# A change to a kernel

A Trainium2 kernel in raw Bass. Each change is traced through the code before it is run; then its result is given, and at the end why.

## The inputs

From the reference program:

~~~python
D_MODEL = 1024
BATCH = 1
SEQ = 256
DEPTH = 2
GRID_W = 64
CTX_LEN = 256
N_MIXERS = 2
N_ATTN_LAYERS = (DEPTH + 1) // 2
N_HGRN_LAYERS = DEPTH // 2
EPS = 1e-6
HEAD_DIM = 64
N_HEADS = D_MODEL // HEAD_DIM
N_KV_HEADS = 4
GROUP = N_HEADS // N_KV_HEADS
WINDOW = 128
BLOCK = 128
ROPE_THETA = 10000.0
ATTN_IN_W = (N_HEADS + 2 * N_KV_HEADS) * HEAD_DIM
HG_EXPAND = 128
HG_HEADS = D_MODEL // HG_EXPAND
HG_DK = HG_EXPAND
HG_DV = D_MODEL // HG_HEADS
HG_DF = HG_HEADS * HG_DK
HG_CHUNK = 32
HG_SPLITS = [HG_DF, 2 * HG_DF, 3 * HG_DF, 3 * HG_DF + D_MODEL]
HG_IN_W = 3 * HG_DF + 2 * D_MODEL
D_FF = 2816
CONV_W = 3
SWA_HEADS = 8
SWA_KV_HEADS = 2
SWA_HEAD_DIM = 64
SWA_WINDOW = 128
SWA_BLOCK = 128
GLA_HEADS = 4
GLA_DK = D_MODEL // 2 // GLA_HEADS
GLA_DV = D_MODEL // GLA_HEADS
GLA_GATE_RANK = 16
GLA_TAU = 16.0
GLA_CHUNK = 64
SWA_Q_W = SWA_HEADS * SWA_HEAD_DIM
SWA_KV_W = SWA_KV_HEADS * SWA_HEAD_DIM
GLA_K_W = GLA_HEADS * GLA_DK
GLA_V_W = GLA_HEADS * GLA_DV
def setup_inputs(seed=0):
    out = dict(first_inputs(seed))
    for name, value in second_inputs(seed + 1).items():
        if name != "x":
            out[name + "_2"] = value
    return out
def setup_inputs(seed=0):
    import zlib
    import numpy as np
    out = dict(_drawn_inputs(seed))
    spreads = {}
    factors = {'norm1_g': 3.311,
     'attn_q_gain': 8.0,
     'attn_k_gain': 8.0,
     'attn_sink': 8.0,
     'hgrn_o_gain': 4.027,
     'hgrn_lb_logits': 4.58,
     'ffn_conv_b': 7.127,
     'ffn1_norm_2': 4.309,
     'mix_norm_2': 3.1,
     'swa_q_norm_2': 8.0,
     'swa_k_norm_2': 8.0,
     'swa_sinks_2': 58.551,
     'gla_gate_bias_2': 3.032,
     'gla_out_norm_2': 6.448,
     'ffn2_norm_2': 5.189}
    for name, (base, spread) in spreads.items():
        noise = np.random.default_rng([zlib.crc32(name.encode()), seed]).standard_normal(out[name].shape)
        drawn = base * np.exp(spread * noise) if base else spread * noise
        out[name] = __import__('jax').numpy.asarray(drawn.astype(out[name].dtype))
    for name, factor in factors.items():
        out[name] = (out[name] * factor).astype(out[name].dtype)
    return out
~~~

## The kernel

This version passes the check below. Parts that the changes do not touch are left out, as marked.

~~~python
import math
from contextlib import ExitStack
import numpy as np
import concourse.bass as bass
from concourse import mybir
F32 = mybir.dt.float32
F32R = mybir.dt.float32r
ALU = mybir.AluOpType
ACT = mybir.ActivationFunctionType
AX_X = mybir.AxisListType.X
P = 128
D = 1024
KD = D // P
T = 256
TT = T // P
FF = 2816
KF = FF // P
HALF = KF // 2
EPS = 1e-6
HD = 64
NEG = -1.0e30
SCALE = HD ** -0.5
LEVELS = [1, 2, 4, 8, 16, 32, 64]
NL = len(LEVELS) + 1
HG_HEADS = 8
GLA_HEADS = 4
GLA_TAU = 16.0
GLA_RANK = 16
X, C = 0, 1
RAW, RING = 4, 4
SLAB = HALF * P
AHEAD = RING
ADA_FIRST, ADA_QKV, ADA_ATT = 8, 24, 16
VEC = {}
# ... lines 35 to 43 left out
VEC_W = _at
CON = {}
# ... lines 46 to 53 left out
CON_W = _at
CON_EARLY = CON["both"][0]
PAIRS = [(j, 4 + j) for j in range(4)] + [(8 + j, 12 + j) for j in range(4)]
SWA_PAIRS = [(j, 4 + j) for j in range(4)]
def plan():
    slabs, panels, start, ada = [], [], {}, []
    def add_ada(count):
        for n in range(len(ada), len(ada) + count):
            ada.append(len(panels))
            panels.append((f"ada{n // 24}", 2 * (n % 24), 2, None, D))
# ... lines 64 to 76 left out
    def ffn(phase, up, down):
        add(phase, up, 0, 2 * KF, D)
        add(phase + "_down", down, 0, 2 * KD, SLAB)
# ... lines 80 to 103 left out
    def tiles(w):
        k, n = w.shape
        return w.reshape(k // P, P, n // P, P).transpose(2, 1, 0, 3).reshape(n // P, P, k)
    def token_major(w):
        n = w.shape[1]
        return w.reshape(2, 4, P, n // 256, 256).transpose(3, 0, 2, 1, 4).reshape(2 * (n // 256), P, D)
    def down(w):
        return w.reshape(2, HALF, P, KD, P).transpose(3, 0, 2, 1, 4).reshape(2 * KD, P, SLAB)
    def pairs(first, second):
        return np.stack([first, second], 1).reshape(-1, P, first.shape[-1])
    def cat(*parts):
        return np.ascontiguousarray(np.concatenate(parts, 0))
# ... lines 116 to 138 left out
        qa, ka, va, qb, kb, vb, rb, lr, ga, gb = (w[:, i:j] for i, j in zip(cut[:-1], cut[1:]))
# ... lines 140 to 154 left out
    def put(name, value):
        at, width = VEC[name]
        vec[:value.shape[0], at:at + width] = value.reshape(value.shape[0], -1)
    def cols(v):
        return np.moveaxis(v.reshape(*v.shape[:-1], -1, P), -1, 0)
    def twice(v):
        return np.moveaxis(np.concatenate([v, v], -1), -1, 0)
    def rows(v):
        return np.broadcast_to(v.reshape(1, -1), (P, v.size))
# ... lines 164 to 190 left out
    def put(name, value):
        at, width = CON[name]
        con[:, at:at + width] = value.reshape(P, width)
# ... lines 194 to 221 left out
CONVS = {"ffn0_x": 0, "ffn0_c": 1, "ffn1": 2}
def tile_plan(start, n_slabs):
    freed, first, count = [], {}, {"v": 0, "a": 0}
    def add(phase, who):
        first.setdefault(phase, len(freed))
        for w in who:
            count[w] += 1
            freed.append((w, count[w]))
# ... lines 230 to 247 left out
def build(nc, dram, out):
    slabs, panels, start, ada = plan()
    freed, first_tile = tile_plan(start, len(slabs))
    with ExitStack() as ctx:
        scopes = [ctx]
        def sb(name, shape, dt=F32):
            return scopes[-1].enter_context(nc.sbuf_tensor(name, shape, dt))
        def sem(name):
            return ctx.enter_context(nc.semaphore(name))
        raw = [sb(f"raw{n}", [P, 2, SLAB]) for n in range(RAW)]
        w_hi = [sb(f"w_hi{n}", [P, SLAB], F32R) for n in range(RING)]
        w_lo = [sb(f"w_lo{n}", [P, SLAB], F32R) for n in range(RING)]
        res = [sb("res_x", [P, KD, T]), sb("res_c", [P, KD, T])]
        h_hi = sb("h_hi", [P, KD, T], F32R)
        h_lo = sb("h_lo", [P, KD, T], F32R)
        h_fp = sb("h_fp", [P, KD, T])
# ... lines 264 to 267 left out
        WIDE = ADA_QKV - 2
        c_wide = sb("c_wide", [P, KD, 2 * WIDE + 2])
        lb = sb("lb", [P, 4, KD])
# ... lines 271 to 275 left out
        gate = [sb(f"gate{n}", [P, T]) for n in range(2)]
        prod = [sb(f"prod{n}", [P, T]) for n in range(2)]
        def V(name, *shape):
            at, width = VEC[name]
            v = vec[:, at:at + width]
            return v if not shape else v.rearrange(shape[0], **shape[1])
        def K(name, cols=None):
            at, width = CON[name]
            return con[:, at:at + (cols or width)]
# ... lines 285 to 289 left out
        psum = [ctx.enter_context(nc.psum_tensor(f"bank{n}", [P, 512], F32)) for n in range(8)]
        NORM, ADA, SUMS, TURN = 4, 5, 6, 7
# ... lines 292 to 297 left out
        lo_ready = sem("lo_ready")
        slab_used = sem("slab_used")
        freed_v = sem("freed_v")
        freed_a = sem("freed_a")
# ... lines 302 to 322 left out
        def freed_by(o):
            who, n = freed[o]
            return (freed_v if who == "v" else freed_a), n
# ... lines 326 to 337 left out
        def split_hi(act, k, i=0):
            if k >= len(slabs):
                return
            p, place, width = slabs[k]
            if place == 0:
                act.wait_ge(raw_ready[p % RAW], 16 * (p // RAW + 1) + i * 16)
            if k >= RING:
                act.wait_ge(slab_used, k - RING + 1 + i * 8)
            act.activation(w_hi[k % RING][:, 0:width], raw[p % RAW][:, place, 0:width], ACT.Copy)\
                .then_inc(hi_ready, 1)
        def split_lo(dve, k, i=0):
            if k >= len(slabs):
                return
            p, place, width = slabs[k]
            dve.wait_ge(hi_ready, k + 1 + i * 8)
            dve.tensor_tensor(w_lo[k % RING][:, 0:width], raw[p % RAW][:, place, 0:width],
                              w_hi[k % RING][:, 0:width], ALU.subtract).then_inc(lo_ready, 1)
        def three(pe, out_ap, a_hi, a_lo, b_hi, b_lo, start, stop):
            pe.matmul(out_ap, a_hi, b_hi, start=start, stop=False)
            pe.matmul(out_ap, a_hi, b_lo, start=False, stop=False)
            return pe.matmul(out_ap, a_lo, b_hi, start=False, stop=stop)
        def multiply(pe, k, o, hi, lo, blocks=KD, first=True, last=True, k0=0, i=0, lap=4, norm=None):
            pe.wait_ge(lo_ready, k + 1 + i * lap)
            bank = psum[o % 4][:, 0:T]
            for b in range(blocks):
                w = slice(b * P, (b + 1) * P)
                if norm is not None:
                    pe.wait_ge(h_ready, KD * norm + b + 1)
                mm = three(pe, bank, w_hi[k % RING][:, w], w_lo[k % RING][:, w], hi[:, k0 + b, :], lo[:, k0 + b, :],
                           first and b == 0, last and b == blocks - 1)
            mm.then_inc(slab_used, 1)
        def bank_free(pe, o):
            if o >= 4:
                pe.wait_ge(*freed_by(o - 4))
        def multiply_tokens(pe, k, o, part, groups=4, width=256, norm=None):
            pe.wait_ge(lo_ready, k + 1)
            for t in range(TT):
                for b in range(groups):
# ... lines 376 to 384 left out
        ADA_PARTS = [(0, ADA_FIRST), (ADA_FIRST, ADA_QKV), (ADA_FIRST + ADA_QKV, ADA_ATT)]
        ADA_BANK = [psum[ADA], psum[ADA], psum[3]]
# ... lines 387 to 398 left out
        def ada_turn_pe(pe, part):
            rows = ADA_PARTS[part][1]
            pe.wait_ge(ada_rows, part + 1)
            for q in range(4):
                mm = pe.transpose(ADA_BANK[part][:, q * rows:(q + 1) * rows],
                                  conv[q // 2][0:rows, (q % 2) * P:(q % 2 + 1) * P], K("ident")[0:rows, 0:rows])
            mm.then_inc(ada_turned, 1)
# ... lines 406 to 427 left out
        def norm_act(act, n, t, base_freed, shift, s_before, mod_parts=None):
            act.wait_ge(eps_set, 1)
            act.activation(warm[:], eps[:], ACT.Sqrt)
            if n:
                act.wait_ge(h_ready, KD * n)
            for k in range(KD):
                if base_freed is None:
                    act.wait_ge((x_in, ctx_in)[t], 16)
                else:
                    act.wait_ge(*freed_by(base_freed + k))
                act.activation(h_fp[:, k, :], res[t][:, k, :], ACT.Square).then_inc(sq_ready, 1)
            act.wait_ge(norm_sum, n + 1)
            act.activation(rms[:], psum[NORM][:, 0:T], ACT.Sqrt, bias=eps[:], scale=1.0 / D).then_inc(rms_ready, 1)
            if s_before:
                act.wait_ge(slab_used, s_before)
            if mod_parts:
                act.wait_ge(mod_ready, mod_parts)
            for k in range(KD):
                act.wait_ge(h_fp_ready, KD * n + k + 1)
                if shift is None:
                    act.activation(h_hi[:, k, :], h_fp[:, k, :], ACT.Copy).then_inc(h_hi_ready, 1)
                else:
                    act.activation(h_hi[:, k, :], h_fp[:, k, :], ACT.Identity, bias=shift(k)).then_inc(h_hi_ready, 1)
        def norm_pe(pe, n):
            for k in range(KD):
                pe.wait_ge(sq_ready, KD * n + k + 1)
                mm = pe.matmul(psum[NORM][:, 0:T], K("ones"), h_fp[:, k, :], start=k == 0, stop=k == KD - 1)
            mm.then_inc(norm_sum, 1)
# ... lines 456 to 464 left out
        def norm_lo(dve, n, k, shift):
            dve.wait_ge(h_hi_ready, KD * n + k + 1)
            if shift is None:
                ins = dve.tensor_tensor(h_lo[:, k, :], h_fp[:, k, :], h_hi[:, k, :], ALU.subtract)
            else:
                ins = dve.scalar_tensor_tensor(h_lo[:, k, :], h_fp[:, k, :], shift(k), h_hi[:, k, :],
                                               ALU.add, ALU.subtract)
            ins.then_inc(h_ready, 1)
# ... lines 473 to 530 left out
        def ffn_up(eng, step, phase, n_ffn, conv_layer):
            with eng.Fori(0, 5) as i:
                for j in range(4):
                    step(eng, phase, n_ffn, conv_layer, j, i * 4 + j, i, i)
            for j in range(20, KF):
                step(eng, phase, n_ffn, conv_layer, j, j, None)
        def ffn_down_act(act, phase):
            for j in range(2 * KD):
                split_hi(act, start[phase + "_down"] + j + AHEAD)
        def residual_dve(dve, phase, t, gain, halves=1):
            s0, o0 = start[phase], first_tile[phase]
            for j in range(KD):
                dve.wait_ge(slab_used, s0 + halves * (j + 1))
                dve.scalar_tensor_tensor(res[t][:, j, :], psum[(o0 + j) % 4][:, 0:T], gain(j), res[t][:, j, :],
                                         ALU.mult, ALU.add).then_inc(freed_v, 1)
                for k in range(halves):
                    split_lo(dve, s0 + halves * j + k + AHEAD)
        def linear_pe(pe, phase, hi, lo, ready=None):
            s0, o0 = start[phase], first_tile[phase]
            for j in range(KD):
                bank_free(pe, o0 + j)
                if ready:
                    ready(j)
                multiply(pe, s0 + j, o0 + j, hi, lo)
        def region():
            scopes.append(ExitStack())
        def close():
            scopes.pop().close()
# ... lines 559 to 580 left out
        hg_v = sb("hg_v", [P, TT, D])
        hg_s = res[C][:].rearrange("p h (d v) -> p h d v", d=2)
        hg_sq = sb("hg_sq", [P, T])
        hg_root = sb("hg_root", [P, T])
        hg_o_hi = sb("hg_o_hi", [P, KD, T], F32R)
        hg_o_lo = sb("hg_o_lo", [P, KD, T], F32R)
        hg_sig = [[h_fp[:, 2 * d + n, :] for n in range(2)] for d in range(2)]
        hg_q = [sb(f"hg_q{n}", [P, T]) for n in range(2)]
        hg_g = [sb(f"hg_g{n}", [P, T]) for n in range(2)]
        hg_k = [[sb(f"hg_k{d}{n}", [P, T]) for n in range(2)] for d in range(2)]
        hg_p = [[sb(f"hg_p{d}{n}", [P, T]) for n in range(2)] for d in range(2)]
        hg_r = [sb(f"hg_r{d}", [P, T]) for d in range(2)]
        hg_u = [sb(f"hg_u{n}", [P, T]) for n in range(2)]
        hg_w = [sb(f"hg_w{n}", [P, T]) for n in range(2)]
        hg_a = [sb(f"hg_a{n}", [P, TT, P]) for n in range(2)]
        hg_kt = h_fp[:, 4:6, :].rearrange("p a (b q) -> p (a b) q", q=P)
# ... lines 597 to 645 left out
        ot_hi = sem("ot_hi")
        ot_ready = sem("ot_ready")
        sig_ready = sem("sig_ready")
        f_ready = sem("f_ready")
        decay_b = sem("decay_b")
        decay_f = sem("decay_f")
        kd_ready = sem("kd_ready")
        kd_ready_b = sem("kd_ready_b")
        kt_done = sem("kt_done")
        kt_ready = sem("kt_ready")
        state_done = sem("state_done")
        state_ready = sem("state_ready")
        uw_ready = sem("uw_ready")
        a_done = sem("a_done")
        a_ready = sem("a_ready")
        pv_done = sem("pv_done")
        lin_sq = sem("lin_sq")
# ... lines 663 to 676 left out
        r_set = sem("r_set")
# ... lines 678 to 683 left out
        def nsink_dve(dve, link):
            link(dve.tensor_scalar(nsink[:, 0:16], V("sink"), -1.0, None, ALU.mult))
            link(dve.tensor_scalar(nsink[:, 16:32], V("swa_sink"), -1.0, None, ALU.mult))
# ... lines 687 to 828 left out
        def turn_act(act, hi, tiles, n0):
            for f in range(tiles):
                act.wait_ge(ot_done, n0 + f + 1)
                act.activation(hi[:, f, :], psum[f % 2][:, 0:T], ACT.Copy).then_inc(ot_hi, 1)
        def turn_dve(dve, hi, lo, tiles, n0):
            for f in range(tiles):
                dve.wait_ge(ot_hi, n0 + f + 1)
                dve.tensor_tensor(lo[:, f, :], psum[f % 2][:, 0:T], hi[:, f, :], ALU.subtract).then_inc(ot_ready, 1)
        STEPS = [1, 2, 4, 8, 16, 32, 64, 128]
        NSTEP = len(STEPS)
        done = {"b": 0, "f": 0}
        def decay_step(eng, way, p, r, m, heads=False):
# ... lines 841 to 851 left out
        def decay_f_step(dve, p, r, m, heads=False):
            decay_step(dve, "f", p, r, m, heads)
        def decay_b_step(pool, p, r, m):
            decay_step(pool, "b", p, r, m)
        def values_pe(pe, phase, first_slab, groups, o, norm=None):
            s0 = start[phase] + first_slab
            for g in range(groups):
                bank_free(pe, o + 2 * g)
                bank_free(pe, o + 2 * g + 1)
                for part in range(2):
                    multiply_tokens(pe, s0 + 2 * g + part, o + 2 * g, part, norm=norm if g == 0 else None)
        def values_act(act, phase, first_slab, groups, o, dst):
            s0 = start[phase] + first_slab
            for g in range(groups):
                act.wait_ge(slab_used, s0 + 2 * g + 2)
                for t in range(TT):
                    act.activation(dst[:, t, g * 256:(g + 1) * 256], psum[(o + 2 * g + t) % 4][:, 0:256], ACT.Copy)\
                        .then_inc(freed_a, 1)
                for part in range(2):
                    split_hi(act, s0 + 2 * g + part + AHEAD)
        def hg_forget_act(act, s, o, n, d):
            act.wait_ge(slab_used, s + 1)
            if n >= 2:
                act.wait_ge(f_ready, n - 1)
            act.activation(hg_sig[d][n % 2], psum[o % 4][:, 0:T], ACT.Sigmoid).then_inc(freed_a, 1)
        def hgc_pe(pe):
            phase = "hg_c"
            s0, o0 = start[phase], first_tile[phase]
            values_pe(pe, phase, 0, 4, o0, norm=4)
            for h in range(HG_HEADS + 1):
                if h < HG_HEADS:
                    for d in range(2):
                        k = 8 + 2 * h + d
                        bank_free(pe, o0 + k)
                        multiply(pe, s0 + k, o0 + k, h_hi, h_lo)
                if h >= 1:
                    g = h - 1
                    pe.wait_ge(kd_ready, g + 1)
                    pe.wait_ge(kd_ready_b, g + 1)
                    if g:
                        pe.wait_ge(kt_ready, g)
                    for d in range(2):
                        for t in range(TT):
                            mm = pe.transpose(psum[TURN][:, (2 * d + t) * P:(2 * d + t + 1) * P],
                                              hg_r[d][:, t * P:(t + 1) * P], K("ident"))
                    mm.then_inc(kt_done, 1)
                    pe.wait_ge(kt_ready, g + 1)
                    if g:
                        pe.wait_ge(state_ready, g)
                    for d in range(2):
                        for t in range(TT):
                            mm = pe.matmul(psum[SUMS][:, d * P:(d + 1) * P], hg_kt[:, 2 * d + t, :],
                                           hg_v[:, t, g * P:(g + 1) * P], start=t == 0, stop=t == TT - 1)
                    mm.then_inc(state_done, 1)
        def hgc_act(act):
            phase = "hg_c"
            s0, o0 = start[phase], first_tile[phase]
            values_act(act, phase, 0, 4, o0, hg_v)
            for h in range(HG_HEADS + 1):
                if h < HG_HEADS:
                    for d in range(2):
                        k = 8 + 2 * h + d
                        hg_forget_act(act, s0 + k, o0 + k, h, d)
                        split_hi(act, s0 + k + AHEAD)
                if h >= 1:
                    g = h - 1
                    act.wait_ge(kt_done, g + 1)
                    if g:
                        act.wait_ge(state_done, g)
                    act.activation(hg_kt, psum[TURN][:].rearrange("p (b q) -> p b q", q=P), ACT.Copy)\
                        .then_inc(kt_ready, 1)
                    act.wait_ge(state_done, g + 1)
                    act.activation(hg_s[:, g, :, :], psum[SUMS][:, 0:2 * P].rearrange("p (d v) -> p d v", v=P), ACT.Copy)\
                        .then_inc(state_ready, 1)
        def hg_start_head(dve, link, h, n, o_f, o_b):
            if 2 <= n < HG_HEADS + 2:
                dve.wait_ge(kd_ready_b, min(n - 1, HG_HEADS))
            for d, o in ((0, o_f), (1, o_b)):
                dve.wait_ge(*freed_by(o))
                link(dve.tensor_scalar(hg_p[d][n % 2][:], hg_sig[d][n % 2], lb[:, 3, h:h + 1], lb[:, 2, h:h + 1],
                                       ALU.mult, ALU.add))
                ins = dve.tensor_scalar(hg_k[d][n % 2][:], hg_p[d][n % 2][:], -1.0, 1.0, ALU.mult, ALU.add)
            ins.then_inc(f_ready, 1)
        def hgc_dve(dve, link):
            phase = "hg_c"
            s0, o0 = start[phase], first_tile[phase]
            for k in range(8):
                split_lo(dve, s0 + k + AHEAD)
            for h in range(HG_HEADS):
                k = 8 + 2 * h
                hg_start_head(dve, link, h, h, o0 + k, o0 + k + 1)
                dve.wait_ge(f_ready, h + 1)
                if h:
                    dve.wait_ge(kt_done, h)
                link(dve.memset(hg_r[0][:], 1.0))
                for m in STEPS[:4]:
                    decay_f_step(dve, hg_p[0][h % 2][:], hg_r[0][:], m)
                split_lo(dve, s0 + k + AHEAD)
                for m in STEPS[4:]:
                    decay_f_step(dve, hg_p[0][h % 2][:], hg_r[0][:], m)
                dve.tensor_tensor(hg_r[0][:], hg_r[0][:], hg_k[0][h % 2][:], ALU.mult).then_inc(kd_ready, 1)
                split_lo(dve, s0 + k + 1 + AHEAD)
        def hgc_pool(pool):
            for h in range(HG_HEADS):
                pool.wait_ge(f_ready, h + 1)
                if h:
                    pool.wait_ge(kt_done, h)
                pool.memset(hg_r[1][:], 1.0).then_inc(r_set, 1)
                pool.wait_ge(r_set, h + 1)
                for m in STEPS:
                    decay_b_step(pool, hg_p[1][h % 2][:], hg_r[1][:], m)
                pool.tensor_tensor(hg_r[1][:], hg_r[1][:], hg_k[1][h % 2][:], ALU.mult).then_inc(kd_ready_b, 1)
        PARTS = [(0, 1), (2, 3), (4, 5, 6), (7, 8, 9)]
        LV = 9
        def hgx_unit_pe(pe, h, l):
            n = HG_HEADS + h
            q = hg_q[n % 2]
            if l < LV:
                a = LV * h + l
                pe.wait_ge(uw_ready, 10 * h + l + 1)
                if l >= 2 or h:
                    pe.wait_ge(a_ready, a - 1)
                for c in range(TT):
                    other = 1 - c if l == 8 else c
                    u = (q if l == 0 else hg_u[l % 2])[:, other * P:(other + 1) * P]
                    mm = pe.matmul(psum[4 + a % 2][:, c * P:(c + 1) * P], hg_w[l % 2][:, c * P:(c + 1) * P], u,
                                   start=True, stop=True)
                mm.then_inc(a_done, 1)
            if 1 <= l:
                a = LV * h + l - 1
                pe.wait_ge(a_ready, a + 1)
                if l == 1 and h:
                    pe.wait_ge(lin_norm, h)
                for c in range(TT):
                    to = 1 - c if l - 1 == 8 else c
                    mm = pe.matmul(psum[SUMS][:, to * P:(to + 1) * P], hg_v[:, c, h * P:(h + 1) * P],
                                   hg_a[a % 2][:, c, :], start=l == 1 and c == 0, stop=False, skip_group_check=True)
                mm.then_inc(pv_done, 1)
            if l == LV:
                pe.wait_ge(uw_ready, 10 * h + 10)
                for d in range(2):
                    mm = pe.matmul(psum[SUMS][:, 0:T], hg_s[:, h, d, :], hg_u[d][:], start=False, stop=d == 1,
                                   skip_group_check=True)
                mm.then_inc(pv_done, 1)
        def hgx_sum_pe(pe, h):
            pe.wait_ge(lin_sq, h + 1)
            if h:
                pe.wait_ge(lin_rms, h)
            pe.matmul(psum[TURN][:, 0:T], K("ones"), hg_sq[:], start=True, stop=True).then_inc(lin_sum, 1)
        def hgx_pe(pe):
            phase = "hg_x"
            s0, o0 = start[phase], first_tile[phase]
            values_pe(pe, phase, 0, 4, o0, norm=5)
            for h in range(HG_HEADS + 1):
                for part in range(4):
                    if h < HG_HEADS:
                        k = 8 + 4 * h + part
                        bank_free(pe, o0 + k)
                        multiply(pe, s0 + k, o0 + k, h_hi, h_lo)
                    if h >= 2 and part == 0:
                        hgx_sum_pe(pe, h - 2)
                    if h >= 1:
                        if h == 1 and part == 0:
                            pe.wait_ge(*freed_by(o0 + 7))
                            pe.wait_ge(state_ready, HG_HEADS)
                        for l in PARTS[part]:
                            hgx_unit_pe(pe, h - 1, l)
            hgx_sum_pe(pe, HG_HEADS - 1)
        def hgx_unit_dve(dve, link, h, l):
            n = HG_HEADS + h
            q, kf, kb = hg_q[n % 2], hg_k[0][n % 2], hg_k[1][n % 2]
            pf, pb, rf, rb = hg_p[0][n % 2], hg_p[1][n % 2], hg_r[0], hg_r[1]
            if l == 0:
                dve.wait_ge(*freed_by(first_tile["hg_x"] + 8 + 4 * h + 3))
                if h == 0:
                    dve.wait_ge(kt_done, HG_HEADS)
                if h:
                    dve.wait_ge(pv_done, 10 * h)
                link(dve.memset(rf[:], 1.0))
                dve.tensor_tensor(hg_w[0][:], kf[:], kb[:], ALU.add).then_inc(uw_ready, 1)
            else:
                if l >= 2:
                    decay_f_step(dve, pf[:], rf[:], STEPS[l - 2])
                    dve.wait_ge(decay_b, 2 * (NSTEP * (HG_HEADS + h) + l - 1))
                if l == 1:
                    dve.wait_ge(r_set, HG_HEADS + h + 1)
                if l >= 2:
                    dve.wait_ge(a_done, LV * h + l - 1)
                if l == LV:
                    dve.wait_ge(a_done, LV * h + LV)
                    dve.tensor_tensor(hg_u[0][:], q[:], pf[:], ALU.mult)
                    dve.tensor_tensor(hg_u[1][:], q[:], pb[:], ALU.mult).then_inc(uw_ready, 1)
                else:
                    m = STEPS[l - 1]
                    def half(x, c):
                        return x[:].rearrange("p (b c m) -> p b c m", c=2, m=m)[:, :, c, :]
                    u, w = hg_u[l % 2], hg_w[l % 2]
                    dve.tensor_tensor(half(u, 1), half(q, 1), half(pf, 1), ALU.mult)
                    dve.tensor_tensor(half(u, 0), half(q, 0), half(pb, 0), ALU.mult)
                    dve.tensor_tensor(half(w, 0), half(kf, 0), half(rf, 0), ALU.mult)
                    dve.tensor_tensor(half(w, 1), half(kb, 1), half(rb, 1), ALU.mult).then_inc(uw_ready, 1)
            if l >= 1:
                a = LV * h + l - 1
                dve.wait_ge(a_done, a + 1)
                if a >= 2:
                    dve.wait_ge(pv_done, 10 * ((a - 2) // LV) + (a - 2) % LV + 1)
                at = psum[4 + a % 2][:, 0:T].rearrange("p (c t) -> p c t", t=P)
                if l - 1 == 8:
                    ins = dve.tensor_copy(hg_a[a % 2][:], at)
                else:
                    mask = K("both")[:, (l - 1) * P:l * P].unsqueeze(1).to_broadcast([P, TT, P])
                    ins = dve.tensor_tensor(hg_a[a % 2][:], at, mask, ALU.mult)
                ins.then_inc(a_ready, 1)
        def hgx_out_dve(dve, link, h):
            n = HG_HEADS + h
            dve.wait_ge(lin_rms, h + 1)
            link(dve.reciprocal(rstd[:], hg_root[:]))
            dve.scalar_tensor_tensor(conv[0][:], psum[SUMS][:, 0:T], V("o_gain"), rstd[:], ALU.mult, ALU.mult)\
                .then_inc(lin_norm, 1)
            dve.wait_ge(lin_norm, h + 1)
            dve.tensor_tensor(prod[0][:], conv[0][:], hg_g[n % 2][:], ALU.mult).then_inc(lin_gated, 1)
            dve.wait_ge(lin_hi, h + 1)
            dve.tensor_tensor(hg_o_lo[:, h, :], prod[0][:], hg_o_hi[:, h, :], ALU.subtract).then_inc(lin_ready, 1)
        def hgx_dve(dve, link):
            phase = "hg_x"
            s0, o0 = start[phase], first_tile[phase]
            dve.wait_ge(con_in, 32)
            for k in range(8):
                split_lo(dve, s0 + k + AHEAD)
            for h in range(HG_HEADS + 1):
                n = HG_HEADS + h
                for part in range(4):
                    if h >= 1:
                        if part == 0 and h >= 2:
                            hgx_out_dve(dve, link, h - 2)
                        for l in PARTS[part]:
                            hgx_unit_dve(dve, link, h - 1, l)
                    if h < HG_HEADS:
                        k = 8 + 4 * h + part
                        split_lo(dve, s0 + k + AHEAD)
                        if part == 3:
                            hg_start_head(dve, link, h, n, o0 + k - 3, o0 + k - 2)
            hgx_out_dve(dve, link, HG_HEADS - 1)
        def hgx_act(act):
            phase = "hg_x"
            s0, o0 = start[phase], first_tile[phase]
            act.wait_ge(state_done, HG_HEADS)
            values_act(act, phase, 0, 4, o0, hg_v)
            for h in range(HG_HEADS + 1):
                n = HG_HEADS + h
                if h < HG_HEADS:
                    for part in range(4):
                        k = 8 + 4 * h + part
                        if part < 2:
                            hg_forget_act(act, s0 + k, o0 + k, n, part)
                        else:
                            act.wait_ge(slab_used, s0 + k + 1)
                            if h >= 2:
                                act.wait_ge(pv_done, 10 * (h - 1))
                                act.wait_ge(lin_gated, h - 1)
                            dst = hg_q if part == 2 else hg_g
                            act.activation(dst[n % 2][:], psum[(o0 + k) % 4][:, 0:T], ACT.Silu).then_inc(freed_a, 1)
                        if h >= 2 and part == 0:
                            hgx_out_act(act, h - 2)
                        split_hi(act, s0 + k + AHEAD)
                if h == HG_HEADS:
                    hgx_out_act(act, h - 2)
                    hgx_out_act(act, h - 1)
        def hgx_out_act(act, h):
            act.wait_ge(pv_done, 10 * h + 10)
            act.activation(hg_sq[:], psum[SUMS][:, 0:T], ACT.Square).then_inc(lin_sq, 1)
            act.wait_ge(lin_sum, h + 1)
            act.activation(hg_root[:], psum[TURN][:, 0:T], ACT.Sqrt, bias=eps[:], scale=1.0 / P).then_inc(lin_rms, 1)
            act.wait_ge(lin_gated, h + 1)
            act.activation(hg_o_hi[:, h, :], prod[0][:], ACT.Copy).then_inc(lin_hi, 1)
        def hgx_pool(pool):
            for h in range(HG_HEADS):
                n = HG_HEADS + h
                pool.wait_ge(f_ready, n + 1)
                if h == 0:
                    pool.wait_ge(kt_done, HG_HEADS)
                else:
                    pool.wait_ge(pv_done, 10 * h)
                pool.memset(hg_r[1][:], 1.0).then_inc(r_set, 1)
                pool.wait_ge(r_set, n + 1)
                for l in range(2, 10):
                    pool.wait_ge(uw_ready, 10 * h + l)
                    decay_b_step(pool, hg_p[1][n % 2][:], hg_r[1][:], STEPS[l - 2])
        UG = 17
        DG = 15
        UNITS_G = [(l, c) for l in range(8) for c in range(TT)] + [(8, 0)]
# ... lines 1143 to 1223 left out
        def gla_root(act, n, h):
            v = HG_HEADS + GLA_HEADS * n + h
            act.wait_ge(lin_sum, v + 1)
            if h >= 2:
                act.wait_ge(lin_norm, HG_HEADS + 2 * GLA_HEADS * n + 2 * (h - 1))
            act.activation(gate[h % 2][:], psum[SUMS][:, 0:T], ACT.Sqrt, bias=eps[:], scale=1.0 / (2 * P))\
                .then_inc(lin_rms, 1)
# ... lines 1231 to 1395 left out
        ATT = [att_units(X), att_units(C)]
        SWA = [swa_units(0), swa_units(1)]
        N_ATT, N_SWA = len(ATT[0]), len(SWA[0])
        def att_dst(t):
            return lambda m: att_q[t][:, m, :] if m < KD else att_k[:, m - KD, t * T:(t + 1) * T]
        def swa_dst(m):
            return swa_q[:, m, :]
        def shift(layer, norm, t):
            return lambda k: mod[:, layer, 8 * (3 * norm) + k, t:t + 1]
        def scale(layer, norm, t):
            return lambda k: mod_g[:, layer, norm, t, k:k + 1]
        def branch(layer, norm, t):
            return lambda k: mod[:, layer, 8 * (3 * norm + 2) + k, t:t + 1]
        def gains(name, n):
            return lambda k: V(name)[:, KD * n + k:KD * n + k + 1]
# ... lines 1411 to 1430 left out
        def _(pool):
            hgc_pool(pool)
            hgx_pool(pool)
            for n in range(2):
                gla_pool(pool, n)
# ... lines 1436 to 1490 left out
        def _(act):
# ... lines 1492 to 1513 left out
                ffn_down_act(act, phase)
            norm_act(act, 4, C, first_tile["ffn0_c_down"], shift(1, 0, C), start["hg_c"])
            hgc_act(act)
            act.wait_ge(f_ready, HG_HEADS)
            norm_act(act, 5, X, first_tile["ffn0_x_down"], shift(1, 0, X), start["hg_x"])
            hgx_act(act)
            for k in range(KD):
# ... lines 1521 to 1546 left out
            def link(ins):
                steps[0] += 1
                ins.then_inc(v_step, 1)
                dve.wait_ge(v_step, steps[0])
# ... lines 1551 to 1631 left out
def kernel(**inputs):
# ... lines 1633 to 1639 left out
    for name, a in host.items():
        sent[f"in_{name}"] = a
        dram[name] = nc.dram_tensor(f"in_{name}", a.shape, _mybir.dt.from_np(a.dtype), kind="ExternalInput").ap()
    out = nc.dram_tensor("out", (P, KD, T), F32, kind="ExternalOutput").ap()
# ... lines 1644 to 1648 left out
~~~

## The check

Each version is built for the chip and then run in the instruction-level simulator with its race detector on. The run must end, and the outputs must be finite and agree with the reference within bounds. A version can fail by a data race, a semaphore race, a deadlock, NaN or inf, wrong values, a read of memory that it has not written, or a refusal by the build. The simulator fills memory that was never written with NaN and refuses most reads of bytes that still belong to an earlier tile. The race detector takes semaphore waits and drains, with what follows from them, as order. Queue order serves between TensorE's matmuls and transposes, except in the row-tile case below; on another engine it does not order a compute instruction's write after an earlier compute instruction's read, whatever the distance. It also counts as data races, when nothing orders them, two engines on one PSUM bank and 32-partition quadrant, reads included; two matmuls from different row tiles of one tiling mode into one bank and quadrant; and two Pool instructions in which different Q7 cores both read or both write the same 16 partitions, the cores being counted from each operand's start partition. A wait on an engine's compute instruction covers its earlier compute instructions. Most reads of SBUF or PSUM bytes last written under another tensor's name are refused, padding included.

## Change 1, to the kernel above

~~~diff
--- before.py
+++ after.py
@@ -366,6 +366,15 @@
                 mm = three(pe, bank, w_hi[k % RING][:, w], w_lo[k % RING][:, w], hi[:, k0 + b, :], lo[:, k0 + b, :],
                            first and b == 0, last and b == blocks - 1)
             mm.then_inc(slab_used, 1)
+        def multiply_half(pe, k, o, hi, lo, half):
+            if half == 0:
+                pe.wait_ge(lo_ready, k + 1)
+            for b in range(half * KD // 2, (half + 1) * KD // 2):
+                w = slice(b * P, (b + 1) * P)
+                mm = three(pe, psum[o % 4][:, 0:T], w_hi[k % RING][:, w], w_lo[k % RING][:, w], hi[:, b, :], lo[:, b, :],
+                           b == 0, b == KD - 1)
+            if half:
+                mm.then_inc(slab_used, 1)
         def bank_free(pe, o):
             if o >= 4:
                 pe.wait_ge(*freed_by(o - 4))
@@ -584,7 +593,6 @@
         hg_root = sb("hg_root", [P, T])
         hg_o_hi = sb("hg_o_hi", [P, KD, T], F32R)
         hg_o_lo = sb("hg_o_lo", [P, KD, T], F32R)
-        hg_sig = [[h_fp[:, 2 * d + n, :] for n in range(2)] for d in range(2)]
         hg_q = [sb(f"hg_q{n}", [P, T]) for n in range(2)]
         hg_g = [sb(f"hg_g{n}", [P, T]) for n in range(2)]
         hg_k = [[sb(f"hg_k{d}{n}", [P, T]) for n in range(2)] for d in range(2)]
@@ -646,6 +654,7 @@
         ot_hi = sem("ot_hi")
         ot_ready = sem("ot_ready")
         sig_ready = sem("sig_ready")
+        p_set = sem("p_set")
         f_ready = sem("f_ready")
         decay_b = sem("decay_b")
         decay_f = sem("decay_f")
@@ -656,6 +665,7 @@
         state_done = sem("state_done")
         state_ready = sem("state_ready")
         uw_ready = sem("uw_ready")
+        uw_ready_b = sem("uw_ready_b")
         a_done = sem("a_done")
         a_ready = sem("a_ready")
         pv_done = sem("pv_done")
@@ -869,69 +879,72 @@
                         .then_inc(freed_a, 1)
                 for part in range(2):
                     split_hi(act, s0 + 2 * g + part + AHEAD)
+        def hg_decays(d, n):
+            return gate[d] if n < HG_HEADS and n % 2 else hg_r[d]
         def hg_forget_act(act, s, o, n, d):
+            h, u = n % HG_HEADS, 2 * n + d
             act.wait_ge(slab_used, s + 1)
-            if n >= 2:
-                act.wait_ge(f_ready, n - 1)
-            act.activation(hg_sig[d][n % 2], psum[o % 4][:, 0:T], ACT.Sigmoid).then_inc(freed_a, 1)
+            if 2 <= n < HG_HEADS + 2:
+                act.wait_ge((kd_ready, kd_ready_b)[d], n - 1)
+            elif n >= 2:
+                act.wait_ge(pv_done, 10 * (h - 1))
+            p = hg_p[d][n % 2]
+            act.activation(p[:], psum[o % 4][:, 0:T], ACT.Sigmoid).then_inc(freed_a, 1)
+            act.wait_ge(*freed_by(o))
+            act.activation(p[:], p[:], ACT.Identity, scale=lb[:, 3, h:h + 1], bias=lb[:, 2, h:h + 1]).then_inc(p_set, 1)
+            act.wait_ge(p_set, u + 1)
+            act.activation(hg_k[d][n % 2][:], p[:], ACT.Identity, scale=-1.0, bias=1.0).then_inc(f_ready, 1)
         def hgc_pe(pe):
             phase = "hg_c"
             s0, o0 = start[phase], first_tile[phase]
             values_pe(pe, phase, 0, 4, o0, norm=4)
             for h in range(HG_HEADS + 1):
-                if h < HG_HEADS:
-                    for d in range(2):
+                g = h - 1
+                for d in range(2):
+                    if h < HG_HEADS:
                         k = 8 + 2 * h + d
                         bank_free(pe, o0 + k)
                         multiply(pe, s0 + k, o0 + k, h_hi, h_lo)
-                if h >= 1:
-                    g = h - 1
-                    pe.wait_ge(kd_ready, g + 1)
-                    pe.wait_ge(kd_ready_b, g + 1)
-                    if g:
-                        pe.wait_ge(kt_ready, g)
-                    for d in range(2):
-                        for t in range(TT):
-                            mm = pe.transpose(psum[TURN][:, (2 * d + t) * P:(2 * d + t + 1) * P],
-                                              hg_r[d][:, t * P:(t + 1) * P], K("ident"))
-                    mm.then_inc(kt_done, 1)
-                    pe.wait_ge(kt_ready, g + 1)
-                    if g:
-                        pe.wait_ge(state_ready, g)
-                    for d in range(2):
-                        for t in range(TT):
-                            mm = pe.matmul(psum[SUMS][:, d * P:(d + 1) * P], hg_kt[:, 2 * d + t, :],
-                                           hg_v[:, t, g * P:(g + 1) * P], start=t == 0, stop=t == TT - 1)
-                    mm.then_inc(state_done, 1)
+                    if h >= 1 and d == 0:
+                        pe.wait_ge(kd_ready, g + 1)
+                        pe.wait_ge(kd_ready_b, g + 1)
+                        if g:
+                            pe.wait_ge(kt_ready, g)
+                        for way in range(2):
+                            for t in range(TT):
+                                mm = pe.transpose(psum[TURN][:, (2 * way + t) * P:(2 * way + t + 1) * P],
+                                                  hg_decays(way, g)[:, t * P:(t + 1) * P], K("ident"))
+                        mm.then_inc(kt_done, 1)
+                    if h >= 1 and d == 1:
+                        pe.wait_ge(kt_ready, g + 1)
+                        if g:
+                            pe.wait_ge(state_ready, g)
+                        for way in range(2):
+                            for t in range(TT):
+                                mm = pe.matmul(psum[SUMS][:, way * P:(way + 1) * P], hg_kt[:, 2 * way + t, :],
+                                               hg_v[:, t, g * P:(g + 1) * P], start=t == 0, stop=t == TT - 1)
+                        mm.then_inc(state_done, 1)
         def hgc_act(act):
             phase = "hg_c"
             s0, o0 = start[phase], first_tile[phase]
             values_act(act, phase, 0, 4, o0, hg_v)
             for h in range(HG_HEADS + 1):
-                if h < HG_HEADS:
-                    for d in range(2):
+                g = h - 1
+                for d in range(2):
+                    if h < HG_HEADS:
                         k = 8 + 2 * h + d
                         hg_forget_act(act, s0 + k, o0 + k, h, d)
                         split_hi(act, s0 + k + AHEAD)
-                if h >= 1:
-                    g = h - 1
-                    act.wait_ge(kt_done, g + 1)
-                    if g:
-                        act.wait_ge(state_done, g)
-                    act.activation(hg_kt, psum[TURN][:].rearrange("p (b q) -> p b q", q=P), ACT.Copy)\
-                        .then_inc(kt_ready, 1)
-                    act.wait_ge(state_done, g + 1)
-                    act.activation(hg_s[:, g, :, :], psum[SUMS][:, 0:2 * P].rearrange("p (d v) -> p d v", v=P), ACT.Copy)\
-                        .then_inc(state_ready, 1)
-        def hg_start_head(dve, link, h, n, o_f, o_b):
-            if 2 <= n < HG_HEADS + 2:
-                dve.wait_ge(kd_ready_b, min(n - 1, HG_HEADS))
-            for d, o in ((0, o_f), (1, o_b)):
-                dve.wait_ge(*freed_by(o))
-                link(dve.tensor_scalar(hg_p[d][n % 2][:], hg_sig[d][n % 2], lb[:, 3, h:h + 1], lb[:, 2, h:h + 1],
-                                       ALU.mult, ALU.add))
-                ins = dve.tensor_scalar(hg_k[d][n % 2][:], hg_p[d][n % 2][:], -1.0, 1.0, ALU.mult, ALU.add)
-            ins.then_inc(f_ready, 1)
+                    if h >= 1 and d == 0:
+                        act.wait_ge(kt_done, g + 1)
+                        if g:
+                            act.wait_ge(state_done, g)
+                        act.activation(hg_kt, psum[TURN][:].rearrange("p (b q) -> p b q", q=P), ACT.Copy)\
+                            .then_inc(kt_ready, 1)
+                    if h >= 1 and d == 1:
+                        act.wait_ge(state_done, g + 1)
+                        act.activation(hg_s[:, g, :, :], psum[SUMS][:, 0:2 * P].rearrange("p (d v) -> p d v", v=P),
+                                       ACT.Copy).then_inc(state_ready, 1)
         def hgc_dve(dve, link):
             phase = "hg_c"
             s0, o0 = start[phase], first_tile[phase]
@@ -939,29 +952,30 @@
                 split_lo(dve, s0 + k + AHEAD)
             for h in range(HG_HEADS):
                 k = 8 + 2 * h
-                hg_start_head(dve, link, h, h, o0 + k, o0 + k + 1)
-                dve.wait_ge(f_ready, h + 1)
-                if h:
-                    dve.wait_ge(kt_done, h)
-                link(dve.memset(hg_r[0][:], 1.0))
+                p, decays = hg_p[0][h % 2][:], hg_decays(0, h)[:]
+                if h >= 2:
+                    dve.wait_ge(kt_done, h - 1)
+                dve.wait_ge(f_ready, 2 * h + 1)
+                link(dve.memset(decays, 1.0))
                 for m in STEPS[:4]:
-                    decay_f_step(dve, hg_p[0][h % 2][:], hg_r[0][:], m)
+                    decay_f_step(dve, p, decays, m)
                 split_lo(dve, s0 + k + AHEAD)
                 for m in STEPS[4:]:
-                    decay_f_step(dve, hg_p[0][h % 2][:], hg_r[0][:], m)
-                dve.tensor_tensor(hg_r[0][:], hg_r[0][:], hg_k[0][h % 2][:], ALU.mult).then_inc(kd_ready, 1)
+                    decay_f_step(dve, p, decays, m)
+                dve.tensor_tensor(decays, decays, hg_k[0][h % 2][:], ALU.mult).then_inc(kd_ready, 1)
                 split_lo(dve, s0 + k + 1 + AHEAD)
         def hgc_pool(pool):
             for h in range(HG_HEADS):
-                pool.wait_ge(f_ready, h + 1)
-                if h:
-                    pool.wait_ge(kt_done, h)
-                pool.memset(hg_r[1][:], 1.0).then_inc(r_set, 1)
+                decays = hg_decays(1, h)[:]
+                if h >= 2:
+                    pool.wait_ge(kt_done, h - 1)
+                pool.wait_ge(f_ready, 2 * h + 2)
+                pool.memset(decays, 1.0).then_inc(r_set, 1)
                 pool.wait_ge(r_set, h + 1)
                 for m in STEPS:
-                    decay_b_step(pool, hg_p[1][h % 2][:], hg_r[1][:], m)
-                pool.tensor_tensor(hg_r[1][:], hg_r[1][:], hg_k[1][h % 2][:], ALU.mult).then_inc(kd_ready_b, 1)
-        PARTS = [(0, 1), (2, 3), (4, 5, 6), (7, 8, 9)]
+                    decay_b_step(pool, hg_p[1][h % 2][:], decays, m)
+                pool.tensor_tensor(decays, decays, hg_k[1][h % 2][:], ALU.mult).then_inc(kd_ready_b, 1)
+        HALVES = [(0,), (1,), (2,), (3, 4), (5,), (6,), (7, 8), (9,)]
         LV = 9
         def hgx_unit_pe(pe, h, l):
             n = HG_HEADS + h
@@ -969,6 +983,8 @@
             if l < LV:
                 a = LV * h + l
                 pe.wait_ge(uw_ready, 10 * h + l + 1)
+                if l:
+                    pe.wait_ge(uw_ready_b, LV * h + l)
                 if l >= 2 or h:
                     pe.wait_ge(a_ready, a - 1)
                 for c in range(TT):
@@ -989,6 +1005,7 @@
                 mm.then_inc(pv_done, 1)
             if l == LV:
                 pe.wait_ge(uw_ready, 10 * h + 10)
+                pe.wait_ge(uw_ready_b, LV * h + LV)
                 for d in range(2):
                     mm = pe.matmul(psum[SUMS][:, 0:T], hg_s[:, h, d, :], hg_u[d][:], start=False, stop=d == 1,
                                    skip_group_check=True)
@@ -1003,26 +1020,30 @@
             s0, o0 = start[phase], first_tile[phase]
             values_pe(pe, phase, 0, 4, o0, norm=5)
             for h in range(HG_HEADS + 1):
-                for part in range(4):
+                for step in range(8):
                     if h < HG_HEADS:
-                        k = 8 + 4 * h + part
-                        bank_free(pe, o0 + k)
-                        multiply(pe, s0 + k, o0 + k, h_hi, h_lo)
-                    if h >= 2 and part == 0:
+                        k = 8 + 4 * h + step // 2
+                        if step % 2 == 0:
+                            bank_free(pe, o0 + k)
+                        multiply_half(pe, s0 + k, o0 + k, h_hi, h_lo, step % 2)
+                    if h >= 2 and step == 0:
                         hgx_sum_pe(pe, h - 2)
                     if h >= 1:
-                        if h == 1 and part == 0:
+                        if h == 1 and step == 0:
                             pe.wait_ge(*freed_by(o0 + 7))
                             pe.wait_ge(state_ready, HG_HEADS)
-                        for l in PARTS[part]:
+                        for l in HALVES[step]:
                             hgx_unit_pe(pe, h - 1, l)
             hgx_sum_pe(pe, HG_HEADS - 1)
+        def half(x, l, side):
+            return x[:].rearrange("p (b c m) -> p b c m", c=2, m=STEPS[l - 1])[:, :, side, :]
         def hgx_unit_dve(dve, link, h, l):
             n = HG_HEADS + h
             q, kf, kb = hg_q[n % 2], hg_k[0][n % 2], hg_k[1][n % 2]
-            pf, pb, rf, rb = hg_p[0][n % 2], hg_p[1][n % 2], hg_r[0], hg_r[1]
+            pf, rf = hg_p[0][n % 2], hg_r[0]
             if l == 0:
                 dve.wait_ge(*freed_by(first_tile["hg_x"] + 8 + 4 * h + 3))
+                dve.wait_ge(f_ready, 2 * n + 2)
                 if h == 0:
                     dve.wait_ge(kt_done, HG_HEADS)
                 if h:
@@ -1032,24 +1053,15 @@
             else:
                 if l >= 2:
                     decay_f_step(dve, pf[:], rf[:], STEPS[l - 2])
-                    dve.wait_ge(decay_b, 2 * (NSTEP * (HG_HEADS + h) + l - 1))
-                if l == 1:
-                    dve.wait_ge(r_set, HG_HEADS + h + 1)
                 if l >= 2:
                     dve.wait_ge(a_done, LV * h + l - 1)
                 if l == LV:
                     dve.wait_ge(a_done, LV * h + LV)
-                    dve.tensor_tensor(hg_u[0][:], q[:], pf[:], ALU.mult)
-                    dve.tensor_tensor(hg_u[1][:], q[:], pb[:], ALU.mult).then_inc(uw_ready, 1)
+                    dve.tensor_tensor(hg_u[0][:], q[:], pf[:], ALU.mult).then_inc(uw_ready, 1)
                 else:
-                    m = STEPS[l - 1]
-                    def half(x, c):
-                        return x[:].rearrange("p (b c m) -> p b c m", c=2, m=m)[:, :, c, :]
                     u, w = hg_u[l % 2], hg_w[l % 2]
-                    dve.tensor_tensor(half(u, 1), half(q, 1), half(pf, 1), ALU.mult)
-                    dve.tensor_tensor(half(u, 0), half(q, 0), half(pb, 0), ALU.mult)
-                    dve.tensor_tensor(half(w, 0), half(kf, 0), half(rf, 0), ALU.mult)
-                    dve.tensor_tensor(half(w, 1), half(kb, 1), half(rb, 1), ALU.mult).then_inc(uw_ready, 1)
+                    dve.tensor_tensor(half(u, l, 1), half(q, l, 1), half(pf, l, 1), ALU.mult)
+                    dve.tensor_tensor(half(w, l, 0), half(kf, l, 0), half(rf, l, 0), ALU.mult).then_inc(uw_ready, 1)
             if l >= 1:
                 a = LV * h + l - 1
                 dve.wait_ge(a_done, a + 1)
@@ -1076,21 +1088,17 @@
             phase = "hg_x"
             s0, o0 = start[phase], first_tile[phase]
             dve.wait_ge(con_in, 32)
-            for k in range(8):
+            for k in range(7):
                 split_lo(dve, s0 + k + AHEAD)
             for h in range(HG_HEADS + 1):
-                n = HG_HEADS + h
-                for part in range(4):
+                for step in range(8):
                     if h >= 1:
-                        if part == 0 and h >= 2:
+                        for l in HALVES[step]:
+                            hgx_unit_dve(dve, link, h - 1, l)
+                        if step == 0 and h >= 2:
                             hgx_out_dve(dve, link, h - 2)
-                        for l in PARTS[part]:
-                            hgx_unit_dve(dve, link, h - 1, l)
-                    if h < HG_HEADS:
-                        k = 8 + 4 * h + part
-                        split_lo(dve, s0 + k + AHEAD)
-                        if part == 3:
-                            hg_start_head(dve, link, h, n, o0 + k - 3, o0 + k - 2)
+                    if step % 2 == 0 and 4 * h + step // 2 <= 4 * HG_HEADS:
+                        split_lo(dve, s0 + 7 + 4 * h + step // 2 + AHEAD)
             hgx_out_dve(dve, link, HG_HEADS - 1)
         def hgx_act(act):
             phase = "hg_x"
@@ -1102,6 +1110,8 @@
                 if h < HG_HEADS:
                     for part in range(4):
                         k = 8 + 4 * h + part
+                        if h >= 2 and part == 0:
+                            hgx_out_act(act, h - 2)
                         if part < 2:
                             hg_forget_act(act, s0 + k, o0 + k, n, part)
                         else:
@@ -1111,8 +1121,6 @@
                                 act.wait_ge(lin_gated, h - 1)
                             dst = hg_q if part == 2 else hg_g
                             act.activation(dst[n % 2][:], psum[(o0 + k) % 4][:, 0:T], ACT.Silu).then_inc(freed_a, 1)
-                        if h >= 2 and part == 0:
-                            hgx_out_act(act, h - 2)
                         split_hi(act, s0 + k + AHEAD)
                 if h == HG_HEADS:
                     hgx_out_act(act, h - 2)
@@ -1127,16 +1135,27 @@
         def hgx_pool(pool):
             for h in range(HG_HEADS):
                 n = HG_HEADS + h
-                pool.wait_ge(f_ready, n + 1)
+                q, kb, pb, rb = hg_q[n % 2], hg_k[1][n % 2], hg_p[1][n % 2], hg_r[1]
                 if h == 0:
                     pool.wait_ge(kt_done, HG_HEADS)
                 else:
                     pool.wait_ge(pv_done, 10 * h)
-                pool.memset(hg_r[1][:], 1.0).then_inc(r_set, 1)
+                pool.memset(rb[:], 1.0).then_inc(r_set, 1)
                 pool.wait_ge(r_set, n + 1)
-                for l in range(2, 10):
-                    pool.wait_ge(uw_ready, 10 * h + l)
-                    decay_b_step(pool, hg_p[1][n % 2][:], hg_r[1][:], STEPS[l - 2])
+                pool.wait_ge(f_ready, 2 * n + 2)
+                pool.wait_ge(*freed_by(first_tile["hg_x"] + 8 + 4 * h + 3))
+                for l in range(1, LV + 1):
+                    if l >= 2:
+                        decay_b_step(pool, pb[:], rb[:], STEPS[l - 2])
+                        pool.wait_ge(a_done, LV * h + l - 1)
+                    if l == LV:
+                        pool.wait_ge(a_done, LV * h + LV)
+                        pool.tensor_tensor(hg_u[1][:], q[:], pb[:], ALU.mult).then_inc(uw_ready_b, 1)
+                    else:
+                        u, w = hg_u[l % 2], hg_w[l % 2]
+                        pool.tensor_tensor(half(u, l, 0), half(q, l, 0), half(pb, l, 0), ALU.mult)
+                        pool.tensor_tensor(half(w, l, 1), half(kb, l, 1), half(rb, l, 1), ALU.mult)\
+                            .then_inc(uw_ready_b, 1)
         UG = 17
         DG = 15
         UNITS_G = [(l, c) for l in range(8) for c in range(TT)] + [(8, 0)]
@@ -1514,7 +1533,6 @@
                 ffn_down_act(act, phase)
             norm_act(act, 4, C, first_tile["ffn0_c_down"], shift(1, 0, C), start["hg_c"])
             hgc_act(act)
-            act.wait_ge(f_ready, HG_HEADS)
             norm_act(act, 5, X, first_tile["ffn0_x_down"], shift(1, 0, X), start["hg_x"])
             hgx_act(act)
             for k in range(KD):
~~~

### Trace

1. Hunks in order.
- `multiply_half`: half a slab's matmuls into `psum[o % 4]`; waits `lo_ready`, increments `slab_used` after half 1.
- `hg_sig` (slots 0..3 of `h_fp`) goes; semaphores `p_set` and `uw_ready_b` arrive.
- `hg_decays`: heads alternate `hg_r[d]` and `gate[d]` in hg_c.
- `hg_forget_act`: ACT makes `hg_p` and `hg_k`; `f_ready` now rises by 2 per head.
- `hgc_pe`, `hgc_act`: transposes after d=0, state product after d=1. `hg_start_head` goes.
- `hgc_dve`, `hgc_pool`: new waits and buffers. `PARTS` becomes `HALVES`.
- `hgx_unit_pe`: waits `uw_ready_b`; `hgx_pe` runs in 8 steps.
- `hgx_unit_dve`: backward halves move to `hgx_pool`; `hgx_dve` reorders `split_lo` and `hgx_out_dve`.
- `hgx_act`: `hgx_out_act` moves before the forget work; the `f_ready` wait before norm 5 goes.

2. `hg_forget_act`, order inside ACT. Sigmoid writes `p` and increments `freed_a`; `act.wait_ge(*freed_by(o))` waits for it. The Identity rewrites `p`, and `p_set` has u+1 = 2n+d+1 increments by then (n=0: 1, 2; n=15, d=1: 32). The third activation reads `p` after that wait, writes `hg_k`, and raises `f_ready` to 2n+d+1. Each semaphore has one incrementing engine. No intermediate value is raced.

3. Can ACT overwrite `hg_p` or `hg_k` too early? n=2 waits `kd_ready` or `kd_ready_b` at 1: head 0's final multiply, on the engine that consumed that direction. n=9 waits for 8, so head 7 is done. n=10 (h=2) waits `pv_done` 10: PE's last product of hg_x head 0 followed `uw_ready` 10 and `uw_ready_b` 9, covering DVE and Pool reads of slot 0. n=15 waits 60, covering head 5, the prior user of slot 1. Closed.

4. Who writes `lb` before ACT reads it? The writer is in left-out lines. DVE already read it in hg_c. ACT waits on `h_fp_ready` through norm 4, which covers DVE's earlier work. No printed line exposes it.

5. `gate` as scratch. Could a feed-forward reader still hold it when Pool runs `memset` for h=1? Pool waits `f_ready` 4; ACT got there through `slab_used`, PE through `lo_ready` from DVE after the FFN. Ordered. Reuse: h=2 writes `hg_r` after `kt_done` 1 (head 0 transposed); h=7 writes `gate` after 6 (head 5 transposed). PE reads `hg_decays(way, g)`, the same name. `gla_root` writes `gate` much later.

6. hg_c progress. At h=1 PE multiplies k=10, waits `kd_ready` 1 and `kd_ready_b` 1, transposes; ACT has finished forget (1,0), waits `kt_done` 1, copies, then does forget (1,1) once PE has multiplied k=11. DVE head 1 needs `f_ready` 3, available after (1,0); its second split needs ACT (1,1), which needs only head 0's kd values. Slabs 10 and 11 were split in DVE head -1's place by the eight initial calls (arguments 4..11 relative). At h=8 only g=7 work remains. No cycle.

7. The removed `f_ready` wait guarded sigmoid slots. `norm_act` now overwrites only `hg_kt` among live aliases (slots 4, 5). ACT has already met `act.wait_ge(state_done, g + 1)` with g=7, so PE has finished reading. Closed.

8. `split_lo` count in `hgx_dve`. First loop: offsets 0..6. Then 7+4h+step//2: 7, 8, 9, 10 for h=0, to 39 at h=8, step 0, guarded by `<= 4 * HG_HEADS`. Former offsets 0..39, same order. PE slab 8+4h+p needs offset 4+4h+p, issued three parts earlier. DVE at (h, p) needs ACT's split of part p-1, which needs only PE's multiply through step 2p-1. That multiply stands before the unit of that step, so it closes.

9. Head boundary in hg_x at h=2. DVE unit (1,0) waits for `hg_g` head 1 freed, `f_ready` 20 and `pv_done` 10, then does `hgx_out_dve(0)`. ACT's `hgx_out_act(0)` needs `lin_sum` 1; PE issues that after its first half of k=16, whose slab is split already. PE unit (1,1) waits `lin_norm` 1, which DVE supplies in step 0. At h=8 the last two outputs run with no forget work. No deadlock.

10. `multiply_half` leaves a group open over other matmuls. Blocks 0..3 start it, 4..7 stop it, in bank o%4 (0..3). Units use banks 4, 5 and `SUMS` 6, and `hgx_sum_pe` uses `TURN` 7. The skill (PSUM) clears bits only in the addressed bank, so the partial sum survives. TensorE order keeps half 1 behind half 0's wait.

11. `uw_ready_b` counts. Pool increments at l=1..9: 9h+l. PE l=1 of head 0 waits 1; l=8 waits 8; l=9 waits 9; head 7's last waits 72. DVE's `uw_ready` still rises ten times a head. `hg_u[l%2]` and `hg_w[l%2]` are rewritten by Pool after `a_done` 9h+l-1, so unit l-2 has been read; at l=1 `pv_done` 10h protects them. DVE and Pool write complementary halves; at l=9, `hg_u[0]` and `hg_u[1]`. All operands are in SBUF, legal for Pool.

12. Pool reads of `pb` and `rb`, then the next `decay_b_step`. Is the later write ordered after those reads? The old `pool.wait_ge(uw_ready, 10 * h + l)` is gone, and `a_done` 9h+l-1 does not cover Pool's own last unit. Anything that orders them would be inside `decay_step`, which is left out. DVE has the identical shape in the passing version: `half(w, 0)` reads `rf`, then `decay_f_step` rewrites it through the same helper, with no printed wait covering it. The helper's body is unknown for both ways; no failure follows from printed lines, but the risk remains. Start partitions all equal 0, so no Q7 core mismatch arises.

13. Values: u half 1 = q·pf, u half 0 = q·pb, w half 0 = kf·rf, w half 1 = kb·rb, as before; the forget affine and 1-p match the old formulas.

14. Weighing: deadlock, counts and buffer reuse close on printed lines. The riskiest new access is Pool's rewrite of `hg_p[1]` and `hg_r[1]` after its own reads; its cross-head form closes with `pool.wait_ge(pv_done, 10 * h)`, while the within-head form rests on the shared left-out helper. A pass is forecast, with a data race as the main alternative.

Verdict before the run: it passes the check (chance of passing: 66 in 100).

### Result

The version passed the check.

## Why change 1 passed

A near version deadlocked:

~~~text
DeadlockException: Deadlock detected!
simulate(): machine quiescent with 17 timeline(s) still parked — deadlock:
  Core 0: ACT waits for PE, PE waits for ACT.
  The program has branches, so an instruction said to be still to come may never run.
  Core 0: ACT is stuck at I-16322 (EventSemaphore, just before kernel.py:892): slab_used (Sem110) is 200 and must be >= 201. PE I-6265 (Matmult, kernel.py:358) would add 1, bu
~~~

From that version to this one:

~~~diff
--- before.py
+++ after.py
@@ -1094,8 +1094,8 @@
                 for step in range(8):
                     if h >= 1:
+                        for l in HALVES[step]:
+                            hgx_unit_dve(dve, link, h - 1, l)
                         if step == 0 and h >= 2:
                             hgx_out_dve(dve, link, h - 2)
-                        for l in HALVES[step]:
-                            hgx_unit_dve(dve, link, h - 1, l)
                     if step % 2 == 0 and 4 * h + step // 2 <= 4 * HG_HEADS:
                         split_lo(dve, s0 + 7 + 4 * h + step // 2 + AHEAD)
@@ -1111,4 +1111,6 @@
                     for part in range(4):
                         k = 8 + 4 * h + part
+                        if h >= 2 and part == 0:
+                            hgx_out_act(act, h - 2)
                         if part < 2:
                             hg_forget_act(act, s0 + k, o0 + k, n, part)
@@ -1120,6 +1122,4 @@
                             dst = hg_q if part == 2 else hg_g
                             act.activation(dst[n % 2][:], psum[(o0 + k) % 4][:, 0:T], ACT.Silu).then_inc(freed_a, 1)
-                        if h >= 2 and part == 0:
-                            hgx_out_act(act, h - 2)
                         split_hi(act, s0 + k + AHEAD)
                 if h == HG_HEADS:
~~~

The weakest place is head h=2 of hg_x. PE now runs `multiply_half(..., step % 2)`, so `slab_used` for k=16 rises only at step 1. Between the halves, `if h >= 2 and step == 0:` calls `hgx_sum_pe(pe, h - 2)`, which waits `lin_sq` 1. Only `hgx_out_act(act, 0)` supplies that increment.

This version calls `hgx_out_act(act, h - 2)` before `hg_forget_act`. `lin_sq` therefore comes without the second half. ACT's later wait for `lin_sum` needs only the first half, and its slab is already split.

The near version called `hg_forget_act` first. Its `act.wait_ge(slab_used, s + 1)` needs step 1, while PE stands at step 0 waiting for `lin_sq`. That matches "ACT waits for PE, PE waits for ACT" and `slab_used` at 200 of 201, with a Matmult that would add the missing increment. The message is cut before naming PE's wait, but the code leaves only `lin_sq`: the other wait on ACT at that step, `bank_free`, is for a tile that ACT freed at h=1. The diff also moves `hgx_out_dve`, but the Vector engine is not in the reported cycle.

Before the change the old order worked because a whole `multiply` preceded the sum. The rule comes from the code and message: an in-order engine cannot supply an increment placed behind its own blocked wait.

On a chip. No chip run of this version is shown, and a pass in the simulator leaves that open.

The trace in hindsight. The forecast was right. Step 9 decided it: `hgx_out_act(0)` needs PE only through the first half of k=16. It did not spell out that the `lin_sq` increment must precede ACT's `slab_used` wait, the cycle in the near run.

Step 8 is false in "which needs only PE's multiply through step 2p-1". From h=2 ACT's part 0 first needs `lin_sum` and `lin_gated` at h-1, its forget work needs `pv_done` 10(h-1), and parts 2 and 3 wait for `pv_done` and `lin_gated` again.

Steps 4 and 12 rested on left-out lines. The pass settles both for the checker: no race was reported on `lb`, nor on Pool's rewrites of `hg_p[1]` and `hg_r[1]`.

To carry over. When a matmul group is split and other work is put between its halves, list what that work waits for. Check that the supplying engine issues it before any wait on the increment that only the second half gives.
